# A change to a kernel

A Trainium2 kernel in raw Bass. Each change is traced through the code before it is run; then its result is given, and at the end why.

## The inputs

From the reference program:

~~~python
D_MODEL = 1024
BATCH = 1
SEQ = 1024
DEPTH = 1
HEAD_DIM = 64
N_Q_HEADS = 8
N_KV_HEADS = 2
Q_PER_KV = N_Q_HEADS // N_KV_HEADS
ATTN_WIDTH = N_Q_HEADS * HEAD_DIM
KV_WIDTH = N_KV_HEADS * HEAD_DIM
WINDOW = 128
BLOCK = 128
ROPE_THETA = 500000.0
ROT_DIM = HEAD_DIM // 4
POOL_WINDOWS = (2, 4, 8, 16)
N_POOL_GROUPS = len(POOL_WINDOWS)
POOL_WIDTH = D_MODEL - ATTN_WIDTH
POOL_GROUP_WIDTH = POOL_WIDTH // N_POOL_GROUPS
MIX_WIDTH = ATTN_WIDTH + POOL_WIDTH
IN_PROJ_WIDTH = ATTN_WIDTH + 2 * KV_WIDTH + POOL_WIDTH
D_FF = 2816
FFN_RESIDUAL_WEIGHT = 0.5
LN_EPS = 1e-5
DEEPNORM_ALPHA = (2.0 * DEPTH) ** 0.25
DEEPNORM_BETA = (8.0 * DEPTH) ** -0.25
N_SUBLAYERS = 3
ADA_WIDTH = 3 * N_SUBLAYERS * D_MODEL
NEG_INF = -1e30
kernel_name = "hymba_swa_sink_multiscale_pool_macaron_deepnorm_adaln"
_drawn_inputs = setup_inputs
def setup_inputs(seed: int = 0) -> dict:
    key = jax.random.key(seed)
    ks = jax.random.split(key, 24)
    L, D = DEPTH, D_MODEL
    def nrm(k, shape, scale):
        return jax.random.normal(k, shape, jnp.float32) * scale
    v_cols = jnp.ones((IN_PROJ_WIDTH,), jnp.float32).at[
        ATTN_WIDTH + KV_WIDTH:ATTN_WIDTH + 2 * KV_WIDTH].set(DEEPNORM_BETA)
    return {
        "x": nrm(ks[0], (BATCH, SEQ, D), 1.0),
        "c": nrm(ks[1], (BATCH, D), 1.0),
        "w_ada": nrm(ks[2], (L, D, ADA_WIDTH), 0.1 * D ** -0.5),
        "b_ada": nrm(ks[3], (L, ADA_WIDTH), 0.01),
        "ffn1_w1": nrm(ks[4], (L, D, D_FF), D ** -0.5),
        "ffn1_w3": nrm(ks[5], (L, D, D_FF), D ** -0.5),
        "ffn1_w2": nrm(ks[6], (L, D_FF, D), DEEPNORM_BETA * D_FF ** -0.5),
        "ln1_g": 1.0 + nrm(ks[7], (L, D), 0.05),
        "ln1_b": nrm(ks[8], (L, D), 0.05),
        "w_in": nrm(ks[9], (L, D, IN_PROJ_WIDTH), D ** -0.5) * v_cols,
        "b_in": nrm(ks[10], (L, IN_PROJ_WIDTH), 0.01),
        "attn_sinks": nrm(ks[11], (L, N_Q_HEADS), 0.5),
        "w_pool": nrm(ks[12], (L, N_POOL_GROUPS, POOL_GROUP_WIDTH, POOL_GROUP_WIDTH), POOL_GROUP_WIDTH ** -0.5),
        "pool_scale": 1.0 + nrm(ks[13], (L, POOL_WIDTH), 0.1),
        "w_out": nrm(ks[14], (L, MIX_WIDTH, D), DEEPNORM_BETA * MIX_WIDTH ** -0.5),
        "b_out": nrm(ks[15], (L, D), 0.01),
        "ln2_g": 1.0 + nrm(ks[16], (L, D), 0.05),
        "ln2_b": nrm(ks[17], (L, D), 0.05),
        "ffn2_w1": nrm(ks[18], (L, D, D_FF), D ** -0.5),
        "ffn2_w3": nrm(ks[19], (L, D, D_FF), D ** -0.5),
        "ffn2_w2": nrm(ks[20], (L, D_FF, D), DEEPNORM_BETA * D_FF ** -0.5),
        "ln3_g": 1.0 + nrm(ks[21], (L, D), 0.05),
        "ln3_b": nrm(ks[22], (L, D), 0.05),
    }
def setup_inputs(seed=0):
    import zlib
    import numpy as np
    out = dict(_drawn_inputs(seed))
    spreads = {}
    factors = {'b_ada': 8.0, 'b_in': 21.408, 'attn_sinks': 30.059, 'b_out': 7.036}
    for name, (base, spread) in spreads.items():
        noise = np.random.default_rng([zlib.crc32(name.encode()), seed]).standard_normal(out[name].shape)
        drawn = base * np.exp(spread * noise) if base else spread * noise
        out[name] = __import__('jax').numpy.asarray(drawn.astype(out[name].dtype))
    for name, factor in factors.items():
        out[name] = (out[name] * factor).astype(out[name].dtype)
    return out
~~~

## The kernel

This version passes the check below. Parts that the changes do not touch are left out, as marked.

~~~python
import concourse.bass as bass
from concourse import mybir
from contextlib import ExitStack
P = 128
D = 1024
S = 1024
H = 512
KC = D // P
FF = 2816
ITER = FF // (2 * P)
HEAD = 64
NH = 8
WIN = (2, 4, 8, 16)
PAD = 16
ALPHA = 2.0 ** 0.25
EPS = 1e-5
# ... lines 17 to 21 left out
MIX0 = 2 * ITER
ADA_EARLY = 2
ADA_UNITS = NVEC - ADA_EARLY
V_BADA, V_LN, V_BOUT, V_BIN, V_PS = 0, 72, 120, 128, 138
NV = 142
C_A, C_B, C_AG, C_AB, C_GATE, C_N = 0, 8, 16, 24, 32, 40
# ... lines 28 to 32 left out
NZ = 10
OUT0 = 2 * NZ
OUT_DMAS = 3
def pair_dmas(n):
    if n < MIX0 or n >= PAIR0[1]:
        return 2
    m = 2 * (n - MIX0)
    if m < OUT0:
        return sum(Z_DMAS[Z_ORDER[m // NZ][m % NZ + j][0]] for j in range(2))
# ... lines 42 to 47 stand in the diff
def layer(nc, t, o_out):
    f32, f32r, u32 = mybir.dt.float32, mybir.dt.float32r, mybir.dt.uint32
    ALU, ACT, AX = mybir.AluOpType, mybir.ActivationFunctionType, mybir.AxisListType
# ... lines 51 to 60 left out
    u_hi = at("u_hi", [P, KC, S], f32r)
    u_lo = at("u_lo", [P, KC, S], f32r)
    acc = at("acc", [P, KC, S], f32)
    w_raw = [at(f"w_raw{s}", [P, 2, KC, P], f32) for s in range(2)]
    w_hi = [at(f"w_hi{s}", [P, 2, KC, P], f32r) for s in range(2)]
    w_lo = [at(f"w_lo{s}", [P, 2, KC, P], f32r) for s in range(2)]
    hid = at("hid", [P, 4, PAD + H], f32)
    scratch = at("scratch", [P, 3, D], f32)
    ident = at("ident", [P, P], f32)
    ones = at("ones", [P, P], f32)
    mean_w = at("mean_w", [P, P], f32)
    vec = at("vec", [P, NV], f32)
    mods = at("mods", [P, NVEC * KC], f32)
    coef = at("coef", [P, 4 * C_N], f32)
# ... lines 75 to 77 left out
    var_eps = small[:, 4:8]
# ... lines 79 to 110 left out
    with ctx:
        ps = ctx.enter_context(nc.psum_tensor("ps", [P, 8, H], f32))
        def sem(name):
            return ctx.enter_context(nc.semaphore(name))
# ... lines 115 to 125 left out
        ab_done, silu_ok, g_ok, gh_ok, gl_ok = (sem(n) for n in ("ab_done", "silu_ok", "g_ok", "gh_ok", "gl_ok"))
        f_done, f_used = sem("f_done"), sem("f_used")
        ada_tile = [sem("ada_tile0"), sem("ada_tile1")]
        ada_acc, ada_red = sem("ada_acc"), sem("ada_red")
        ln_sum, ln_mean, ln_cent, ln_sq, sq_used = (sem(n) for n in ("ln_sum", "ln_mean", "ln_cent", "ln_sq", "sq_used"))
        ln_var, ln_veps, ln_rstd, ln_diag, ln_bc, ln_t = (sem(n) for n in ("ln_var", "ln_veps", "ln_rstd", "ln_diag", "ln_bc", "ln_t"))
        u32_ok, uh_ok, ul_ok, acc_ok = (sem(n) for n in ("u32_ok", "uh_ok", "ul_ok", "acc_ok"))
        z_done, z_used, o_used = sem("z_done"), sem("z_used"), sem("o_used")
        sink_in, tab_in, rope_in, mask_ok, sink_ok = sem("sink_in"), sem("tab_in"), sem("rope_in"), sem("mask_ok"), sem("sink_ok")
        shuf_ok, rope_s, rope_c, rope_ok = sem("shuf_ok"), sem("rope_s"), sem("rope_c"), sem("rope_ok")
        v_t, v_ok = sem("v_t"), sem("v_ok")
        pad_ok, win_ok, diff_ok, carry_ok = sem("pad_ok"), sem("win_ok"), sem("diff_ok"), sem("carry_ok")
        pool_done, ph_ok, pl_ok = sem("pool_done"), sem("ph_ok"), sem("pl_ok")
# ... lines 139 to 145 stand in the diff
        def new_input(st, c):
            if st == 0:
                return acc[:, c, tok(1)]
            return x_u32[:, c % 2] if st == 1 else scratch[:, 1 + c % 2, 0:H]
# ... lines 150 to 152 left out
        def load_ffn_pair(sp, f, i, j):
            for a, w in enumerate((w1[f], w3[f])):
                src = w.rearrange("(k p) n -> p k n", p=P)[:, :, bass.ds(i * (2 * P) + j * P, P)]
                sp.dma_start(w_raw[j][:, a], src).then_inc(raw_in[j], 16)
        def load_w2(sp, f, i):
            src = w2[f].rearrange("(m j p) n -> m p j n", p=P, j=2)[bass.ds(i, 1)]
            sp.dma_start(w2_raw[:, :, :], src.rearrange("m p j n -> (m p) j n")).then_inc(w2_in, 16)
        def load_mix_pair(sp, n):
            for j in range(2):
                m = 2 * (n - MIX0) + j
                dst = w_raw[n % 2][:, j]
                if m < OUT0:
                    kind, c = Z_ORDER[m // NZ][m % NZ]
                    src = t["w_in"].rearrange("(k p) n -> p k n", p=P)
# ... lines 167 to 173 left out
                else:
                    col = (m - OUT0) % KC * P
                    wo = t["w_out"][:, col:col + P]
                    for a in range(2):
                        src = wo[a * 4 * HEAD:(a + 1) * 4 * HEAD].rearrange("(c d) n -> d c n", d=HEAD)
# ... lines 179 to 183 left out
        def _(sp):
# ... lines 185 to 210 left out
            for n in range(MIX0 + 2, PAIR0[1]):
                sp.wait_ge(wl_ok, n - 1)
                load_mix_pair(sp, n)
            for j in range(2):
                sp.wait_ge(wl_ok, PAIR0[1] + j - 1)
                load_ffn_pair(sp, 1, 0, j)
            sp.wait_ge(yl_ok, 16)
            sp.wait_ge(pl_ok, 8)
            load_w2(sp, 1, 0)
            with sp.Fori(0, ITER - 1) as i:
# ... lines 221 to 227 stand in the diff
                sp.wait_ge(stored[s], 16 * (2 * KC // 4))
        @block.gpsimd
        def _(pool):
            pool.memset(ident[:, :], 0.0).then_inc(small_ok, 1)
            pool.memset(ones[:, :], 1.0).then_inc(small_ok, 1)
            pool.memset(mean_w[:, :], 1.0 / D).then_inc(small_ok, 1)
# ... lines 234 to 271 left out
        def split_product(pe, out, w_h, w_l, x_h, x_l, start, stop):
            pe.matmul(out, w_h, x_h, start=start, stop=False)
            pe.matmul(out, w_h, x_l, start=False, stop=False)
# ... lines 275 to 295 stand in the diff
                    pe.wait_ge(w2l_ok, 2 * (ITER * f + i) + 2)
                for d in range(d0, d1):
                    above(pe, f_used, 2 * KC * (ITER * f + i) + KC * h + d - 1)
                    out = ps[:, 4 + d % 2]
                    for j in range(2):
                        mm = split_product(pe, out, w2_hi[:, j, d * P:(d + 1) * P], w2_lo[:, j, d * P:(d + 1) * P],
                                           g_hi[:, h, j], g_lo[:, h, j], j == 0, j == 1)
                    mm.then_inc(f_done, 1)
            def ada_reduce(i):
                pe.wait_ge(ada_acc, KC * i + KC)
                for c in range(KC):
# ... lines 307 to 313 stand in the diff
                for b in range(4):
                    mm = pe.matmul(ps[:, 7, b:b + 1], scratch[:, 0, H + b * P:H + (b + 1) * P], mean_w[:, 0:1], start=True, stop=True)
                mm.then_inc(ln_var, 1)
            def spread(s):
                pe.wait_ge(ln_diag, s + 1)
                pe.matmul(ps[:, 7], ones[:, :], scratch[:, 1, 0:H], start=True, stop=True).then_inc(ln_bc, 1)
            pe.wait_ge(const_ok, 1)
            pe.wait_ge(c_in, 16)
            pe.transpose(ps[:, 3, 0:KC], c_rows[:, :], ident[0:KC, 0:KC]).then_inc(c_tr, 1)
# ... lines 323 to 325 left out
            def x_transpose(r):
                h, c = r // KC, r % KC
                above(pe, ul_ok, r - 3)
                for b in range(4):
                    mm = pe.transpose(ps[:, 4 + r % 4, b * P:(b + 1) * P], x_nat[:, 4 * h + b, c * P:(c + 1) * P], ident[:, :])
                mm.then_inc(x_tr, 1)
            for v in (1, 0):
                pe.wait_ge(early_acc[v], KC)
                for c in range(KC):
                    mm = pe.matmul(ps[:, 3, v * KC + c:v * KC + c + 1], acc[:, v, c * P:(c + 1) * P], ones[:, 0:1], start=True, stop=True)
            mm.then_inc(mod0_ps, 1)
# ... lines 337 to 340 left out
            def ffn(f):
                if f == 0:
                    def more_x(r0, r1):
# ... lines 344 to 350 stand in the diff
                    up(0, 0, 1, 1)
                    ada_reduce(0)
# ... lines 353 to 362 stand in the diff
                def steady(i, ada):
                    up(f, i, 0, 0)
                    up(f, i, 1, 0)
                    down(f, i - 1, 1)
# ... lines 367 to 374 left out
                with pe.Fori(ADA_UNITS if f == 0 else 1, ITER - 1) as i:
                    steady(i, False)
                i, s = ITER - 1, 4 * f
# ... lines 378 to 403 stand in the diff
                    mm = pe.transpose(ps[:, 4 + 2 * h, b * P:(b + 1) * P], v_tr[:, b * P:(b + 1) * P], ident[:, :])
                mm.then_inc(v_t, 1)
            def scores(n):
# ... lines 407 to 411 left out
                for c in range(4):
                    out = ps[:, 2 + c // 2, c % 2 * 2 * P:(c % 2 + 1) * 2 * P]
                    k0, out = (0, out[:, P:]) if b == 0 else ((b - 1) * P, out)
                    mm = pe.matmul(out, q_sb[rows, c, q0:q0 + P], k_sb[rows, k0:(b + 1) * P], start=True, stop=True)
                mm.then_inc(sc_done, 1)
            def transposes(n):
                pe.wait_ge(prob_ok, n + 1)
                for c in range(4):
                    mm = pe.transpose(ps[:, 4, c * P:(c + 1) * P], probs[:, c], ident[:, :])
                mm.then_inc(t_done, 1)
            def values(n):
# ... lines 423 to 426 left out
                mm = pe.matmul(ps[:, 5], v_sb[:, b], pt[:, 0], start=True, stop=(b == 0))
                if b > 0:
                    mm = pe.matmul(ps[:, 5], v_sb[:, b - 1], pt[:, 1], start=False, stop=True)
                mm.then_inc(pv_done, 1)
            def pool_mix(r):
                pe.wait_ge(diff_ok, r + 1)
                pe.wait_ge(tab_in, 32)
# ... lines 434 to 456 stand in the diff
                    v_transposes(1)
                if 1 <= s <= 8:
# ... lines 459 to 471 left out
                if s >= 1:
                    values(7 + s)
# ... lines 474 to 482 stand in the diff
                    spread(2)
            ffn(1)
# ... lines 485 to 498 stand in the diff
        @block.scalar
        def _(act):
            def w_split(n, slot, landed, used):
                if used is not None:
                    act.wait_ge(*used)
                act.wait_ge(raw_in[slot], landed)
                act.activation(w_hi[slot][:, :, :, :], w_raw[slot][:, :, :, :], ACT.Copy).then_inc(wh_ok, 1)
            def w2_split(f, i):
                above(act, f_done, 2 * KC * (ITER * f + i))
                act.wait_ge(w2_in, 16 * (ITER * f + i + 1))
                for j in range(2):
                    act.activation(w2_hi[:, j], w2_raw[:, j], ACT.Copy).then_inc(w2h_ok, 1)
            def silu(f, i, j, h):
                e = 4 * (ITER * f + i) + 2 * h + j
                act.wait_ge(ab_done, 2 * e + 1)
                act.activation(hid[:, j, 0:H], ps[:, 2 * j], ACT.Silu).then_inc(silu_ok, 1)
            def gate_hi(f, i, j, h):
                e = 4 * (ITER * f + i) + 2 * h + j
# ... lines 517 to 543 stand in the diff
                    (1, 4, t["b_in"][:, 512:IN_W], 6), (1, 10, t["pool_scale"], 4)]
            for r, row, src, n in rows:
                act.dma_start(vec_rows[r][row:row + n, :], src.rearrange("a (n p) -> (a n) p", p=P)).then_inc(vec_in, 16)
            for a in range(2):
                src = t["b_in"][:, a * 256:(a + 1) * 256].rearrange("a (c d) -> (a c) d", d=HEAD)
                act.dma_start(vec_rows[1][0:4, a * HEAD:(a + 1) * HEAD], src).then_inc(vec_in, 16)
# ... lines 550 to 553 left out
            def ffn(f):
                st, s = 4 * f, 4 * f - 1
                last = ITER - 1
                if f == 0:
# ... lines 558 to 560 left out
                    for c in range(KC):
                        input_hi(1, c)
                        if c == 3:
                            silu(0, 0, 0, 0)
                            gate_hi(0, 0, 0, 0)
                    w2_split(0, 0)
                else:
                    silu(1, 0, 0, 0)
                    gate_hi(1, 0, 0, 0)
                    w2_split(1, 0)
                    squares(3)
                silu(f, 0, 1, 0)
                gate_hi(f, 0, 1, 0)
# ... lines 574 to 579 stand in the diff
                        gate_hi(f, i, j, 1)
                        w_split(None, j, raw_count(PAIR0[f] + j) + 32 * (i + 1),
                                (ab_done, 8 * (ITER * f + i) + 6 + 2 * j))
# ... lines 583 to 589 left out
                with act.Fori(1, last) as i:
                    steady(i)
                for j in range(2):
# ... lines 593 to 603 stand in the diff
                    w_split(MIX0 + 1, 1, raw_count(MIX0 + 1), (ab_done, 8 * last + 8))
            ffn(0)
            def next_pair(m):
                n = MIX0 + m // 2 + 2
                w_split(n, n % 2, raw_count(n), (z_done, m + 1))
            def drain(m):
                h = m // NZ
                kind, c = Z_ORDER[h][m % NZ]
                act.wait_ge(z_done, m + 1)
# ... lines 613 to 644 left out
            def attn_hi(n):
                b, rows = n // 2, slice(n % 2 * HEAD, (n % 2 + 1) * HEAD)
                act.wait_ge(pv_done, n + 1)
                act.activation(u_hi[rows, 0:4, b * P:(b + 1) * P], ps[rows, 5].rearrange("p (c q) -> p c q", c=4), ACT.Copy).then_inc(yh_ok, 1)
            def pool_hi(r):
                h, g = r // 4, r % 4
                act.wait_ge(pool_done, r + 1)
                act.activation(u_hi[:, 4 + g, tok(h)], ps[:, 7], ACT.Copy, scale=vec[:, V_PS + g:V_PS + g + 1]).then_inc(ph_ok, 1)
            for c in range(KC):
                input_hi(2, c)
# ... lines 655 to 660 stand in the diff
            next_pair(3)
            v_store(0)
# ... lines 663 to 669 left out
                    drain(7)
                    next_pair(7)
# ... lines 672 to 677 stand in the diff
                    exps(s)
                drain(NZ + s)
# ... lines 680 to 697 left out
            squares(2)
            next_pair(OUT0 + KC + 1)
            next_pair(OUT0 + KC + 3)
            for c in range(KC):
# ... lines 702 to 714 stand in the diff
            def w_low(slot, n):
                dve.wait_ge(wh_ok, n + 1)
                dve.tensor_tensor(w_lo[slot][:, :, :, :], w_raw[slot][:, :, :, :], w_hi[slot][:, :, :, :].bitcast(f),
                                  ALU.subtract).then_inc(wl_ok, 1)
            def w2_low(f_, i):
                for j in range(2):
                    dve.wait_ge(w2h_ok, 2 * (ITER * f_ + i) + j + 1)
                    dve.tensor_tensor(w2_lo[:, j], w2_raw[:, j], w2_hi[:, j].bitcast(f), ALU.subtract).then_inc(w2l_ok, 1)
            def gated(f_, i, j, h):
                e = 4 * (ITER * f_ + i) + 2 * h + j
                dve.wait_ge(silu_ok, e + 1)
                dve.wait_ge(ab_done, 2 * e + 2)
                above(dve, gl_ok, e - 1)
# ... lines 728 to 734 stand in the diff
                    dve.wait_ge(f_done, q + 1)
# ... lines 736 to 741 stand in the diff
                    above(dve, ada_red, i)
                    dve.tensor_scalar(scratch[:, 2], scratch[:, k % 2], c_act[:, k:k + 1], None, ALU.mult).then_inc(ada_acc, 1)
                else:
                    dve.wait_ge(ada_acc, KC * i + k)
                    dve.scalar_tensor_tensor(scratch[:, 2], scratch[:, k % 2], c_act[:, k:k + 1], scratch[:, 2],
                                             ALU.mult, ALU.add).then_inc(ada_acc, 1)
# ... lines 748 to 756 left out
            def coefs(st):
                cf = C_N * st
# ... lines 759 to 768 left out
                if st == 1:
                    bias = vec[:, V_BOUT:V_BOUT + KC]
                    coef_op(dve.tensor_tensor, small[:, 56:64], gate, bias, ALU.mult)
                    coef_op(dve.tensor_tensor, ab, ab, small[:, 56:64], ALU.add)
                else:
                    coef_op(dve.tensor_scalar, gate, gate, 0.5, None, ALU.mult)
# ... lines 775 to 826 stand in the diff
                    low(KC - 1)
            dve.wait_ge(cact_ok, 1)
            for v in (1, 0):
                for k in range(KC):
                    dve.wait_ge(ada_in[v * KC + k], 16)
                    if k == 0:
                        dve.tensor_scalar(acc[:, v], ada_sb[v][:, k], c_act[:, k:k + 1], None, ALU.mult).then_inc(early_acc[v], 1)
                    else:
                        dve.wait_ge(early_acc[v], k)
                        dve.scalar_tensor_tensor(acc[:, v], ada_sb[v][:, k], c_act[:, k:k + 1], acc[:, v],
                                                 ALU.mult, ALU.add).then_inc(early_acc[v], 1)
            dve.wait_ge(vec_t, 2)
            dve.tensor_copy(vec[:, :], ps[:, 2, 0:NV]).then_inc(vec_ok, 1)
# ... lines 840 to 847 left out
            def ffn(f_):
                last = ITER - 1
                if f_ == 0:
# ... lines 851 to 868 left out
                    ada_store(0)
                    dve.wait_ge(mod_ok, 2)
# ... lines 871 to 885 stand in the diff
                    if ada:
                        for k in range(6, KC):
                            ada_step(i, k)
                    gated(f_, i, 1, 1)
# ... lines 890 to 917 left out
                with dve.Fori(ADA_UNITS if f_ == 0 else 1, last) as i:
                    steady(i, False)
                s = 4 * f_
                gated(f_, last, 0, 0)
# ... lines 922 to 958 stand in the diff
                dve.wait_ge(rope_in, 32 * (h + 1))
                tmp = hid[:, r % 2, 0:H]
                above(dve, rope_ok, r - 1)
# ... lines 962 to 965 left out
                dve.tensor_tensor(tmp, tmp, rope[:, 1], ALU.mult).then_inc(rope_s, 1)
# ... lines 967 to 976 left out
            def windows(r):
# ... lines 978 to 981 left out
                n, src = 1, x
# ... lines 983 to 1035 left out
            def masked_t(n):
                dve.wait_ge(t_done, n + 1)
                above(dve, pv_done, n)
                for a in range(2):
                    dve.tensor_tensor(pt[:, a], ps[:, 4].rearrange("p (c q) -> p c q", c=4),
                                      own_t[:, a].unsqueeze(1).broadcast_to([P, 4, P]), ALU.mult).then_inc(pt_ok, 1)
            def attn_low(n):
                b, rows = n // 2, slice(n % 2 * HEAD, (n % 2 + 1) * HEAD)
                dve.wait_ge(yh_ok, n + 1)
                dve.tensor_tensor(u_lo[rows, 0:4, b * P:(b + 1) * P], ps[rows, 5].rearrange("p (c q) -> p c q", c=4),
                                  u_hi[rows, 0:4, b * P:(b + 1) * P].bitcast(f), ALU.subtract).then_inc(yl_ok, 1)
# ... lines 1047 to 1054 stand in the diff
            dve.wait_ge(f_used, 2 * KC * ITER)
            total(1)
            dve.memset(pool_in[:, :, 0:PAD], 0.0).then_inc(pad_ok, 1)
# ... lines 1058 to 1095 left out
            for s in range(9):
# ... lines 1097 to 1105 left out
                if s < 7 and s % 2 == 0:
                    next_pair(OUT0 + 1 + s)
                if s >= 5:
                    pool_low(s - 1)
                    if s < 8:
# ... lines 1111 to 1120 stand in the diff
            deviation(2)
            diagonal(2)
            out_residual(OUT0 + KC + 3)
            next_pair(OUT0 + KC + 3)
            input_chunks(4, 0, 3)
            out_residual(OUT0 + KC + 4)
            input_chunks(4, 3, 6)
            out_residual(OUT0 + KC + 5)
            next_pair(OUT0 + KC + 5)
            input_chunks(4, 6, KC)
# ... lines 1131 to 1144 stand in the diff
    import numpy as np
    rot = HEAD // 4
# ... lines 1147 to 1171 left out
~~~

## The check

Each version is built for the chip and then run in the instruction-level simulator with its race detector on. The run must end, and the outputs must be finite and agree with the reference within bounds. A version can fail by a data race, a semaphore race, a deadlock, NaN or inf, wrong values, a read of memory that it has not written, or a refusal by the build. The simulator fills memory that was never written with NaN and refuses most reads of bytes that still belong to an earlier tile.

## Change 1, to the kernel above

~~~diff
--- before.py
+++ after.py
@@ -42,6 +42,8 @@
     return 2 * OUT_DMAS
 def raw_count(n):
     return 16 * sum(pair_dmas(x) for x in range(n % 2, n + 1, 2))
+def sum_count(s):
+    return (KC - 1) * (s + 1) if s < 1 else (KC - 1) * s + 1
 def above(eng, sem, n):
     if not isinstance(n, int) or n > 0:
         eng.wait_ge(sem, n)
@@ -139,7 +141,8 @@
         sc_done, prev_ok, sel_ok, max_ok, neg_ok, sd_ok = (sem(n) for n in ("sc_done", "prev_ok", "sel_ok", "max_ok", "neg_ok", "sd_ok"))
         exp_ok, den_ok, rec_ok, prob_ok = sem("exp_ok"), sem("den_ok"), sem("rec_ok"), sem("prob_ok")
         t_done, pt_ok, pv_done, yh_ok, yl_ok = (sem(n) for n in ("t_done", "pt_ok", "pv_done", "yh_ok", "yl_ok"))
-        fin_ok, fin_t, fin_sb = sem("fin_ok"), sem("fin_t"), sem("fin_sb")
+        fin_ok, fin_t = sem("fin_ok"), sem("fin_t")
+        fin_sb = [sem("fin_sb0"), sem("fin_sb1")]
         stored = [sem(f"stored{i}") for i in range(4)]
         def tok(h):
             return slice(h * H, (h + 1) * H)
@@ -221,7 +224,7 @@
                 prefetch(1, i)
             for r in range(2 * KC):
                 h, c = r // KC, r % KC
-                sp.wait_ge(fin_sb, r + 1)
+                sp.wait_ge(fin_sb[r % 2], r // 2 + 1)
                 dst = o_out[h * H:(h + 1) * H, c * P:(c + 1) * P].rearrange("(b p) n -> p b n", p=P)
                 sp.dma_start(dst, w_raw[0][:, r % 4 // 2, 4 * (r % 2):4 * (r % 2) + 4]).then_inc(stored[r % 4], 16)
             for s in range(4):
@@ -275,21 +278,34 @@
             return pe.matmul(out, w_l, x_h, start=False, stop=stop)
         @block.tensor
         def _(pe):
-            def chunk_product(out, slot, a, h, stage=None):
+            def chunk_product(out, slot, a, h, inside=None):
                 for k in range(KC):
-                    if stage is not None:
-                        pe.wait_ge(ul_ok, KC * stage + k + 1)
                     mm = split_product(pe, out, w_hi[slot][:, a, k], w_lo[slot][:, a, k],
                                        u_hi[:, k, tok(h)], u_lo[:, k, tok(h)], k == 0, k == KC - 1)
+                    if inside and k in inside:
+                        inside[k]()
                 return mm
-            def up(f, i, j, h, stage=None, between=None):
+            def staged_product(out, slot, h, stage, done, inside=None):
+                for k in range(KC):
+                    pe.wait_ge(ul_ok, KC * stage + k + 1)
+                    for a in range(2):
+                        mm = split_product(pe, ps[:, out + a], w_hi[slot][:, a, k], w_lo[slot][:, a, k],
+                                           u_hi[:, k, tok(h)], u_lo[:, k, tok(h)], k == 0, k == KC - 1)
+                        if k == KC - 1:
+                            mm.then_inc(done, 1)
+                    if inside and k in inside:
+                        inside[k]()
+            def up(f, i, j, h, stage=None, between=None, inside=None):
                 e = 4 * (ITER * f + i) + 2 * h + j
                 pe.wait_ge(wl_ok, PAIR0[f] + 2 * i + j + 1)
                 above(pe, g_ok, e - 1)
-                chunk_product(ps[:, 2 * j], j, 0, h, stage).then_inc(ab_done, 1)
+                if stage is not None:
+                    staged_product(2 * j, j, h, stage, ab_done, inside)
+                    return
+                chunk_product(ps[:, 2 * j], j, 0, h).then_inc(ab_done, 1)
                 if between:
                     between()
-                chunk_product(ps[:, 2 * j + 1], j, 1, h).then_inc(ab_done, 1)
+                chunk_product(ps[:, 2 * j + 1], j, 1, h, inside).then_inc(ab_done, 1)
             def down(f, i, h, d0=0, d1=KC):
                 if d0 == 0:
                     pe.wait_ge(gl_ok, 4 * (ITER * f + i) + 2 * h + 2)
@@ -307,7 +323,7 @@
                     mm = pe.matmul(ps[:, 6, c:c + 1], scratch[:, 2, c * P:(c + 1) * P], ones[:, 0:1], start=True, stop=True)
                 mm.then_inc(ada_red, 1)
             def mean(s):
-                pe.wait_ge(ln_sum, s + 1)
+                pe.wait_ge(ln_sum, sum_count(s))
                 pe.matmul(ps[:, 6], mean_w[:, :], scratch[:, 0, 0:H], start=True, stop=True).then_inc(ln_mean, 1)
             def variance(s):
                 pe.wait_ge(sq_used, KC * (s + 1))
@@ -344,7 +360,8 @@
                         pe.wait_ge(x_in1, 16)
                         for r in range(r0, r1):
                             x_transpose(r)
-                    up(0, 0, 0, 0, stage=0, between=lambda: more_x(KC, KC + 4))
+                    up(0, 0, 0, 0, stage=0)
+                    more_x(KC, KC + 4)
                     up(0, 0, 1, 0, between=lambda: more_x(KC + 4, KC + 6))
                     more_x(KC + 6, 2 * KC)
                     up(0, 0, 0, 1, stage=1)
@@ -353,10 +370,8 @@
                     down(0, 0, 0)
                 else:
                     pe.wait_ge(o_used, 2 * KC)
-                    up(1, 0, 0, 0, stage=4)
-                    mean(3)
-                    up(1, 0, 1, 0, between=lambda: variance(3))
-                    spread(3)
+                    up(1, 0, 0, 0, stage=4, inside={0: lambda: mean(3)})
+                    up(1, 0, 1, 0, between=lambda: variance(3), inside={4: lambda: spread(3)})
                     down(1, 0, 0)
                     up(1, 0, 0, 1, stage=5)
                     up(1, 0, 1, 1)
@@ -378,26 +393,27 @@
                 up(f, i, 0, 0)
                 up(f, i, 1, 0)
                 down(f, i - 1, 1)
-                up(f, i, 0, 1)
-                down(f, i, 0)
-                up(f, i, 1, 1, between=lambda: mean(s))
+                up(f, i, 0, 1, between=lambda: down(f, i, 0), inside={2: lambda: mean(s)})
+                up(f, i, 1, 1)
+                variance(s)
                 down(f, i, 1, 0, 2)
-                variance(s)
-                down(f, i, 1, 2, 5)
                 spread(s)
-                down(f, i, 1, 5, KC)
+                down(f, i, 1, 2, KC)
             ffn(0)
-            def project(m, stage=None):
+            def project(m, stage=None, inside=None):
                 if m < 2:
                     pe.wait_ge(g_ok, 4 * ITER)
                 elif m - 2 < OUT0:
-                    pe.wait_ge(z_used, m - 1)
+                    pe.wait_ge(z_used, m - 1 + (stage is not None))
                 else:
                     pe.wait_ge(o_used, m - 1 - OUT0)
                 if m % 2 == 0:
                     pe.wait_ge(wl_ok, MIX0 + m // 2 + 1)
                 h = m // NZ if m < OUT0 else (m - OUT0) // KC
-                chunk_product(ps[:, m % 2], m // 2 % 2, m % 2, h, stage).then_inc(z_done, 1)
+                if stage is not None:
+                    staged_product(0, m // 2 % 2, h, stage, z_done)
+                else:
+                    chunk_product(ps[:, m % 2], m // 2 % 2, m % 2, h, inside).then_inc(z_done, 1)
             def v_transposes(h):
                 pe.wait_ge(z_used, NZ * h + 2)
                 for b in range(4):
@@ -434,23 +450,25 @@
                 above(pe, pl_ok, r)
                 pe.matmul(ps[:, 7], w_pool[:, r % 4], hid[:, 2 + r % 2, PAD:], start=True, stop=True).then_inc(pool_done, 1)
             project(0, stage=2)
-            project(1)
-            mean(1)
-            for m in range(2, 5):
-                project(m)
-                if m == 3:
-                    v_transposes(0)
+            project(2, inside={3: lambda: mean(1)})
+            project(3)
+            v_transposes(0)
+            project(4)
+            project(5)
             variance(1)
-            project(5)
+            project(6)
             spread(1)
-            for m in range(6, NZ):
+            for m in range(7, NZ):
                 project(m)
             for s in range(NZ):
                 if 1 <= s <= 8:
                     transposes(s - 1)
                 if s < 8:
                     scores(s)
-                project(NZ + s, stage=3 if s == 0 else None)
+                if s == 0:
+                    project(NZ, stage=3)
+                elif s > 1:
+                    project(NZ + s)
                 if s < 4:
                     pool_mix(s)
                 if s == 3:
@@ -474,9 +492,7 @@
             pe.wait_ge(yl_ok, 16)
             pe.wait_ge(pl_ok, 8)
             for m in range(KC):
-                project(OUT0 + KC + m)
-                if m == 0:
-                    mean(2)
+                project(OUT0 + KC + m, inside={0: lambda: mean(2)} if m == 0 else None)
                 if m == 2:
                     variance(2)
                 if m == 3:
@@ -485,14 +501,22 @@
             def finish(r):
                 h, c = r // KC, r % KC
                 pe.wait_ge(fin_ok, r + 1)
-                above(pe, fin_sb, r - 1)
+                above(pe, fin_sb[r % 2], r // 2)
                 for b in range(4):
                     mm = pe.transpose(ps[:, r % 2, b * P:(b + 1) * P], acc[:, c, h * H + b * P:h * H + (b + 1) * P], ident[:, :])
                 mm.then_inc(fin_t, 1)
-            for r in range(KC):
+            pe.wait_ge(g_ok, 8 * ITER)
+            for r in range(4):
                 finish(r)
             mean(5)
-            variance(5)
+            for r in range(4, KC):
+                finish(r)
+            for c in range(KC):
+                pe.wait_ge(ln_sq, KC * 5 + c + 1)
+                for b in range(4):
+                    mm = pe.matmul(ps[:, 2 + b, 0:1], scratch[:, 1 + c % 2, H + b * P:H + (b + 1) * P], mean_w[:, 0:1],
+                                   start=(c == 0), stop=(c == KC - 1))
+                mm.then_inc(sq_used, 1)
             spread(5)
             for r in range(KC, 2 * KC):
                 finish(r)
@@ -517,27 +541,41 @@
                 act.wait_ge(g_ok, e + 1)
                 above(act, f_done, 2 * KC * (ITER * f + i - 1) + KC * h + KC)
                 act.activation(g_hi[:, h, j], hid[:, 2 + j, 0:H], ACT.Copy).then_inc(gh_ok, 1)
-            def squares(s):
+            def squares(s, c0=0, c1=KC):
                 h = s % 2
-                for c in range(KC):
+                for c in range(c0, c1):
                     act.wait_ge(ln_cent, KC * s + c + 1)
                     if c >= 2:
                         act.wait_ge(sq_used, KC * s + c - 1)
                     act.activation(scratch[:, 1 + c % 2, H:], acc[:, c, tok(h)], ACT.Square).then_inc(ln_sq, 1)
             def input_hi(st, c):
                 h, n, cf = st % 2, KC * st + c, C_N * (st // 2)
-                act.wait_ge(u32_ok, n + 1)
                 if st < 2:
+                    act.wait_ge(u32_ok, n + 1)
                     act.activation(acc[:, c, tok(h)], ps[:, 4 + (KC * h + c) % 4], ACT.Copy, scale=ALPHA).then_inc(acc_ok, 1)
-                else:
+                    act.activation(u_hi[:, c, tok(h)], new_input(st, c), ACT.Copy).then_inc(uh_ok, 1)
+                    return
+                a, b = (coef[:, cf + x + c:cf + x + c + 1] for x in (C_A, C_B))
+                act.wait_ge(ln_t, n - 2 * KC + 1)
+                act.wait_ge(ul_ok, n - 1)
+                act.activation(new_input(st, c), acc[:, c, tok(h)], ACT.Identity, bias=b, scale=a).then_inc(u32_ok, 1)
+                act.activation(u_hi[:, c, tok(h)], acc[:, c, tok(h)], ACT.Identity, bias=b, scale=a).then_inc(uh_ok, 1)
+            def keep(st, c0=0, c1=KC):
+                h, cf = st % 2, C_N * (st // 2)
+                for c in range(c0, c1):
+                    act.wait_ge(uh_ok, KC * st + c + 1)
                     act.activation(acc[:, c, tok(h)], acc[:, c, tok(h)], ACT.Identity, bias=coef[:, cf + C_AB + c:cf + C_AB + c + 1],
                                    scale=coef[:, cf + C_AG + c:cf + C_AG + c + 1]).then_inc(acc_ok, 1)
-                act.activation(u_hi[:, c, tok(h)], new_input(st, c), ACT.Copy).then_inc(uh_ok, 1)
+            def affine(h, c):
+                s = 4 + h
+                g, b = (vec[:, V_LN + (4 + v) * KC + c:V_LN + (4 + v) * KC + c + 1] for v in range(2))
+                act.wait_ge(ln_t, KC * s + c + 1)
+                act.activation(acc[:, c, tok(h)], acc[:, c, tok(h)], ACT.Identity, bias=b, scale=g).then_inc(fin_ok, 1)
             def finish(r):
                 act.wait_ge(fin_t, r + 1)
                 above(act, stored[r % 4], 16 * (r // 4))
                 act.activation(w_raw[0][:, r % 4 // 2, 4 * (r % 2):4 * (r % 2) + 4], ps[:, r % 2].rearrange("p (b n) -> p b n", b=4),
-                               ACT.Copy).then_inc(fin_sb, 1)
+                               ACT.Copy).then_inc(fin_sb[r % 2], 1)
             act.dma_start(c_rows[:, :], t["c"].rearrange("a (n p) -> (a n) p", p=P)).then_inc(c_in, 16)
             rows = [(0, 0, t["b_ada"], 72), (0, 72, t["ln1_g"], 8), (0, 80, t["ln1_b"], 8), (0, 88, t["ln2_g"], 8),
                     (0, 96, t["ln2_b"], 8), (0, 104, t["ln3_g"], 8), (0, 112, t["ln3_b"], 8), (0, 120, t["b_out"], 8),
@@ -574,6 +612,7 @@
                 if f == 1:
                     for c in range(KC):
                         input_hi(5, c)
+                    keep(5)
                 def half1(i):
                     for j in range(2):
                         silu(f, i, j, 1)
@@ -593,11 +632,12 @@
                     silu(f, last, j, 0)
                     gate_hi(f, last, j, 0)
                 w2_split(f, last)
+                squares(4 * f, 0, 4)
                 silu(f, last, 0, 1)
                 gate_hi(f, last, 0, 1)
                 if f == 0:
                     w_split(MIX0, 0, raw_count(MIX0), (ab_done, 8 * last + 6))
-                squares(4 * f)
+                squares(4 * f, 4, KC)
                 silu(f, last, 1, 1)
                 gate_hi(f, last, 1, 1)
                 if f == 0:
@@ -655,6 +695,7 @@
             drain(0)
             drain(1)
             next_pair(1)
+            keep(2)
             squares(1)
             drain(2)
             drain(3)
@@ -672,6 +713,7 @@
             drain(8)
             drain(9)
             next_pair(9)
+            keep(3)
             for s in range(NZ):
                 if s < 8:
                     before_scores(s)
@@ -702,13 +744,24 @@
                 input_hi(4, c)
                 if c == 3:
                     next_pair(OUT0 + KC + 5)
+            keep(4)
             next_pair(OUT0 + KC + 7)
             ffn(1)
-            for r in range(KC):
+            for c in range(KC):
+                affine(0, c)
+            for r in range(0, 4, 2):
                 finish(r)
-            squares(5)
-            for r in range(KC, 2 * KC):
-                finish(r)
+            for c in range(KC):
+                act.wait_ge(ln_cent, KC * 5 + c + 1)
+                act.wait_ge(sq_used, KC * 5 + c - 1)
+                act.activation(scratch[:, 1 + c % 2, H:], acc[:, c, tok(1)], ACT.Square).then_inc(ln_sq, 1)
+                if c % 4 == 3:
+                    finish(4 + c // 4 * 2)
+            affine(1, 0)
+            for c in range(1, KC):
+                affine(1, c)
+                if c % 2 == 1:
+                    finish(KC + c - 1)
         @block.vector
         def _(dve):
             f = f32
@@ -728,7 +781,16 @@
                 dve.tensor_tensor(hid[:, 2 + j, 0:H], hid[:, j, 0:H], ps[:, 2 * j + 1], ALU.mult).then_inc(g_ok, 1)
                 dve.wait_ge(gh_ok, e + 1)
                 dve.tensor_tensor(g_lo[:, h, j], hid[:, 2 + j, 0:H], g_hi[:, h, j].bitcast(f), ALU.subtract).then_inc(gl_ok, 1)
-            def residual(f_, i, h, d0=0, d1=KC):
+            def add_total(s, d, used):
+                if d == 0:
+                    return
+                dve.wait_ge(*used)
+                own = sum_count(s - 1) if s else 0
+                first = scratch[:, 0, 0:H] if d > 1 else acc[:, 0, tok(s % 2)]
+                above(dve, ln_mean, s)
+                above(dve, ln_sum, own + d - 1)
+                dve.tensor_tensor(scratch[:, 0, 0:H], first, acc[:, d, tok(s % 2)], ALU.add).then_inc(ln_sum, 1)
+            def residual(f_, i, h, d0=0, d1=KC, s=None):
                 cf = C_N * (0 if f_ == 0 else 2) + C_GATE
                 for d in range(d0, d1):
                     q = 2 * KC * (ITER * f_ + i) + KC * h + d
@@ -736,6 +798,8 @@
                     above(dve, f_used, q + 1 - KC)
                     dve.scalar_tensor_tensor(acc[:, d, tok(h)], ps[:, 4 + d % 2], coef[:, cf + d:cf + d + 1], acc[:, d, tok(h)],
                                              ALU.mult, ALU.add).then_inc(f_used, 1)
+                    if s is not None:
+                        add_total(s, d, (f_used, q + 1))
             def ada_step(i, k):
                 dve.wait_ge(ada_tile[k % 2], 16 * (4 * i + k // 2 + 1))
                 if k == 0:
@@ -775,52 +839,53 @@
             def total(s):
                 h = s % 2
                 dve.tensor_reduce(scratch[:, 0, 0:H], acc[:, :, tok(h)].rearrange("p c n -> p n c"), AX.X, ALU.add).then_inc(ln_sum, 1)
-            def centre(s):
+            def add_square(s, c):
+                sq, sq_sum = scratch[:, 1 + c % 2, H:], scratch[:, 0, H:]
+                dve.wait_ge(ln_sq, KC * s + c + 1)
+                if c == 0:
+                    dve.tensor_copy(sq_sum, sq).then_inc(sq_used, 1)
+                else:
+                    dve.wait_ge(sq_used, KC * s + c)
+                    dve.tensor_tensor(sq_sum, sq_sum, sq, ALU.add).then_inc(sq_used, 1)
+            def centre(s, c0=0, c1=KC, sums=True):
                 h = s % 2
                 dve.wait_ge(ln_mean, s + 1)
-                sq_sum = scratch[:, 0, H:]
-                def add_square(c):
-                    dve.wait_ge(ln_sq, KC * s + c + 1)
-                    sq = scratch[:, 1 + c % 2, H:]
-                    if c == 0:
-                        dve.tensor_copy(sq_sum, sq).then_inc(sq_used, 1)
-                    else:
-                        dve.wait_ge(sq_used, KC * s + c)
-                        dve.tensor_tensor(sq_sum, sq_sum, sq, ALU.add).then_inc(sq_used, 1)
-                for c in range(KC):
+                for c in range(c0, c1):
                     dve.tensor_tensor(acc[:, c, tok(h)], acc[:, c, tok(h)], ps[:, 6], ALU.subtract).then_inc(ln_cent, 1)
-                    if c >= 2:
-                        add_square(c - 2)
-                add_square(KC - 2)
-                add_square(KC - 1)
+                    if c >= 2 and sums:
+                        add_square(s, c - 2)
+                if c1 == KC and sums:
+                    add_square(s, KC - 2)
+                    add_square(s, KC - 1)
             def deviation(s):
                 dve.wait_ge(ln_var, s + 1)
-                dve.tensor_scalar(var_eps, ps[:, 7, 0:4], EPS, None, ALU.add).then_inc(ln_veps, 1)
+                var = ps[:, 7, 0:4] if s < 5 else ps[:, 2:6, 0]
+                dve.tensor_scalar(var_eps, var, EPS, None, ALU.add).then_inc(ln_veps, 1)
             def diagonal(s):
                 dve.wait_ge(ln_rstd, s + 1)
                 dve.tensor_tensor(scratch[:, 1, 0:H].rearrange("p (b n) -> p b n", b=4),
                                   ident[:, :].unsqueeze(1).broadcast_to([P, 4, P]),
                                   rstd.unsqueeze(2).broadcast_to([P, 4, P]), ALU.mult).then_inc(ln_diag, 1)
-            def input_chunks(st, c0=0, c1=KC, tail=True):
+            def normal(s, c):
+                if c == 0:
+                    dve.wait_ge(ln_bc, s + 1)
+                src = acc[:, c, tok(s % 2)]
+                dve.tensor_tensor(src, src, ps[:, 7], ALU.mult).then_inc(ln_t, 1)
+            def input_chunks(st, c0=0, c1=KC):
                 h, cf = st % 2, C_N * (st // 2)
                 def low(c):
                     dve.wait_ge(uh_ok, KC * st + c + 1)
+                    dve.wait_ge(u32_ok, KC * st + c + 1)
                     dve.tensor_tensor(u_lo[:, c, tok(h)], new_input(st, c), u_hi[:, c, tok(h)].bitcast(f),
                                       ALU.subtract).then_inc(ul_ok, 1)
                 for c in range(c0, c1):
-                    a, b = (coef[:, cf + x + c:cf + x + c + 1] for x in (C_A, C_B))
                     if st < 2:
+                        a, b = (coef[:, cf + x + c:cf + x + c + 1] for x in (C_A, C_B))
                         dve.wait_ge(x_tr, KC * st + c + 1)
-                        src = ps[:, 4 + (KC * h + c) % 4]
+                        above(dve, ul_ok, KC * st + c - 1)
+                        dve.tensor_scalar(new_input(st, c), ps[:, 4 + (KC * h + c) % 4], a, b, ALU.mult, ALU.add).then_inc(u32_ok, 1)
                     else:
-                        s = st - 2
-                        if c == 0:
-                            dve.wait_ge(ln_bc, s + 1)
-                        src = acc[:, c, tok(h)]
-                        dve.tensor_tensor(src, src, ps[:, 7], ALU.mult).then_inc(ln_t, 1)
-                        dve.wait_ge(ln_t, KC * s + c + 1)
-                    above(dve, ul_ok, KC * st + c - 1)
-                    dve.tensor_scalar(new_input(st, c), src, a, b, ALU.mult, ALU.add).then_inc(u32_ok, 1)
+                        normal(st - 2, c)
                     if c >= 1:
                         low(c - 1)
                 if c1 == KC:
@@ -871,15 +936,21 @@
                     coef_op(dve.tensor_scalar, coef[:, C_GATE:C_GATE + KC], mods[:, 2 * KC:3 * KC], 1.0, None, ALU.add)
                     coef_op(dve.tensor_scalar, coef[:, C_GATE:C_GATE + KC], coef[:, C_GATE:C_GATE + KC], 0.5, None, ALU.mult)
                 else:
-                    total(3)
+                    centre(3, 0, 4)
                     gated(1, 0, 0, 0)
                     w2_low(1, 0)
-                    centre(3)
+                    centre(3, 4, KC)
                     deviation(3)
                     diagonal(3)
                     gated(1, 0, 1, 0)
-                    input_chunks(5)
-                    residual(1, 0, 0)
+                    input_chunks(5, 0, 2)
+                    dve.wait_ge(acc_ok, KC * 5)
+                    for c in range(KC):
+                        residual(1, 0, 0, c, c + 1)
+                        if c % 2 == 1 and c < 6:
+                            input_chunks(5, c // 2 + 2, c // 2 + 3)
+                    input_chunks(5, 5, KC)
+                    dve.wait_ge(acc_ok, KC * 6)
                 def half1(i, ada=False):
                     gated(f_, i, 0, 1)
                     w_low(0, PAIR0[f_] + 2 * i + 2)
@@ -922,37 +993,29 @@
                 gated(f_, last, 1, 0)
                 residual(f_, last - 1, 1)
                 w2_low(f_, last)
+                residual(f_, last, 0, s=s)
+                centre(s, 0, 4)
                 gated(f_, last, 0, 1)
-                if f_ == 0:
-                    w_low(0, MIX0)
-                residual(f_, last, 0)
-                dve.wait_ge(f_used, 2 * KC * (ITER * f_ + last) + KC)
-                total(s)
-                centre(s)
+                centre(s, 4, KC)
                 gated(f_, last, 1, 1)
-                residual(f_, last, 1, 0, 2)
+                residual(f_, last, 1, 0, 1)
                 deviation(s)
                 diagonal(s)
-                residual(f_, last, 1, 2, 5)
                 if f_ == 0:
+                    residual(0, last, 1, 1, 4)
+                    w_low(0, MIX0)
+                    for c in range(4, KC):
+                        residual(0, last, 1, c, c + 1)
+                        input_chunks(2, c - 4, c - 3)
                     w_low(1, MIX0 + 1)
-                    input_chunks(2, 0, 3)
-                    residual(0, last, 1, 5, KC)
-                    input_chunks(2, 3, KC)
+                    input_chunks(2, 4, KC)
                 else:
-                    last_chunks(0, 0, 3)
-                    residual(1, last, 1, 5, KC)
-                    last_chunks(0, 3, KC)
-            def last_chunks(h, c0, c1):
-                s = 4 + h
-                for c in range(c0, c1):
-                    if c == 0:
-                        dve.wait_ge(ln_bc, s + 1)
-                    g, b = (vec[:, V_LN + (4 + v) * KC + c:V_LN + (4 + v) * KC + c + 1] for v in range(2))
-                    src = acc[:, c, tok(h)]
-                    dve.tensor_tensor(src, src, ps[:, 7], ALU.mult).then_inc(ln_t, 1)
-                    dve.wait_ge(ln_t, KC * s + c + 1)
-                    dve.tensor_scalar(src, src, g, b, ALU.mult, ALU.add).then_inc(fin_ok, 1)
+                    residual(1, last, 1, 1, 3, s=5)
+                    for c in range(3, KC):
+                        residual(1, last, 1, c, c + 1, s=5)
+                        normal(4, c - 3)
+                    for c in range(KC - 3, KC):
+                        normal(4, c)
             ffn(0)
             def rotate(r, x):
                 h = r // 5
@@ -1047,8 +1110,10 @@
             def out_residual(m):
                 d, h = (m - OUT0) % KC, (m - OUT0) // KC
                 dve.wait_ge(z_done, m + 1)
+                dve.wait_ge(acc_ok, KC * (3 + h))
                 dve.scalar_tensor_tensor(acc[:, d, tok(h)], ps[:, m % 2], coef[:, C_N + C_GATE + d:C_N + C_GATE + d + 1],
                                          acc[:, d, tok(h)], ALU.mult, ALU.add).then_inc(o_used, 1)
+                add_total(2 + h, d, (o_used, m - OUT0 + 1))
             def next_pair(m):
                 n = MIX0 + m // 2 + 2
                 w_low(n % 2, n)
@@ -1111,10 +1176,9 @@
                         windows(s)
                 if s >= 1:
                     attn_low(7 + s)
-            dve.wait_ge(o_used, KC)
-            total(2)
+            centre(2, 0, 4)
             out_residual(OUT0 + KC)
-            centre(2)
+            centre(2, 4, KC)
             out_residual(OUT0 + KC + 1)
             next_pair(OUT0 + KC + 1)
             out_residual(OUT0 + KC + 2)
@@ -1131,14 +1195,24 @@
             out_residual(OUT0 + KC + 6)
             out_residual(OUT0 + KC + 7)
             next_pair(OUT0 + KC + 7)
-            dve.wait_ge(o_used, 2 * KC)
             ffn(1)
-            dve.wait_ge(f_used, 4 * KC * ITER)
-            total(5)
-            centre(5)
+            def finish(r):
+                dve.wait_ge(fin_t, r + 1)
+                above(dve, stored[r % 4], 16 * (r // 4))
+                dve.tensor_copy(w_raw[0][:, r % 4 // 2, 4 * (r % 2):4 * (r % 2) + 4],
+                                ps[:, r % 2].rearrange("p (b n) -> p b n", b=4)).then_inc(fin_sb[r % 2], 1)
+            for r in (1, 3):
+                finish(r)
+            centre(5, 0, KC, sums=False)
+            for r in (5, 7):
+                finish(r)
             deviation(5)
             diagonal(5)
-            last_chunks(1, 0, KC)
+            for c in range(KC):
+                normal(5, c)
+                if c >= 3 and c % 2 == 1:
+                    finish(KC + c - 2)
+            finish(2 * KC - 1)
 _PARAMS = ["w_ada", "b_ada", "ffn1_w1", "ffn1_w3", "ffn1_w2", "ln1_g", "ln1_b", "w_in", "b_in", "attn_sinks", "w_pool",
            "pool_scale", "w_out", "b_out", "ln2_g", "ln2_b", "ffn2_w1", "ffn2_w3", "ffn2_w2", "ln3_g", "ln3_b"]
 def _tables():
~~~

### Trace

1. The hunks in order:
 - `sum_count` is new and sets `ln_sum` targets.
 - `fin_sb` splits into two semaphores; the `sp` store loop waits on `fin_sb[r % 2]`.
 - PE: `staged_product` fills two banks per k; `up` takes `inside`; `mean` waits on `sum_count(s)`.
 - PE: `ffn(0)` start, `ffn(1)` start and the last FFN iteration are reordered; `project` and its order change; m=11 merges with m=10.
 - PE tail: `g_ok` wait, `finish` split, and `variance(5)` replaced by matmuls into column 0 of banks 2 to 5.
 - ACT: `squares` takes ranges; `input_hi` computes the affine itself; `keep`, `affine` and a new tail appear.
 - DVE: `add_total`, `add_square`, `centre`, `deviation`, `normal`, `input_chunks`, residual order, and a new tail with odd `finish`.

2. `ln_sum` counts. Does each `mean(s)` target match? `add_total` returns at d=0 and adds 1 for d=1..7, so s=0 gives 7. `total(1)` adds 1, giving 8 = `sum_count(1)`. Then s=2, 3, 4, 5 give 15, 22, 29, 36; the formula 7s+1 gives the same. At d=1, `above(dve, ln_mean, s)` holds the overwrite of `scratch[:, 0, 0:H]` until the previous mean has read it, and `wait_ge(*used)` covers the residual just written. Closed.

3. `staged_product` banks. `project(0, stage=2)` fills banks 0 and 1 and increments `z_done` twice, in m order, since the skill's TensorE page has matmuls complete in program order. The two groups have separate banks, so one `start` does not clear the other. For m=10 the wait is `z_used >= 10`, freeing both banks (m=8 and m=9). The loop skips s=1, so m=11 is not repeated; m=12 waits for `z_used >= 11`. Closed.

4. Last FFN iteration with f=0, a cycle? PE runs `up(f,i,0,1)` with `down(f,i,0)` between the chunks and `mean(0)` after k=2 of the second. `mean(0)` needs `ln_sum` 7, from DVE `residual(f_, last, 0, s=s)`, which needs only the eight `f_done` of that `down`. DVE then does `centre(s, 0, 4)`: at c=2 it needs square 0 and at c=3 square 1. ACT's `squares(4 * f, 0, 4)` provides them; its c=2 waits for `sq_used` 1, its c=3 for 2. Both are supplied. The second half runs through `gated(f_, last, 0, 1)`, whose `ab_done` PE issues after the mean. `variance(0)` waits for `sq_used` 8, available before `gated(f_, last, 1, 1)`. Down d=0,1 precede `spread`, and DVE drains d=0 before `deviation`; down d=2 follows `spread` and needs residual 0 only. No cycle.

5. `input_hi` for st ≥ 2. Who writes `scratch[:, 1 + c % 2, 0:H]`? ACT now does, after `ln_t` at n-15, meaning `normal(st-2, c)` has completed, which itself followed `ln_bc` and so the read of the diagonal. The slot's former reader is `low(n-2)`, closed by `act.wait_ge(ul_ok, n - 1)`. `low` waits on both `uh_ok` and `u32_ok`. `keep` rewrites `acc` after `uh_ok`; residual adds are held by `acc_ok` 24, 32, 40 and 48, matching stages 2, 3, 4 and 5. Closed.

6. Start of `ffn(1)`. `mean(3)` needs `ln_sum` 22, complete after `out_residual(OUT0 + KC + 7)`. `centre(3, 4, KC)` follows `gated(1, 0, 0, 0)`, while ACT does `squares(3)` after `gate_hi` and `w2_split`. `variance(3)` needs `sq_used` 32 and `spread(3)` needs the diagonal, which DVE writes before `gated(1, 0, 1, 0)`. The residuals wait for `acc_ok` 40, given by ACT's `keep(4)` before ACT enters `ffn(1)`. No cycle.

7. Tail, PSUM. Banks 0 to 3 are free after `pe.wait_ge(g_ok, 8 * ITER)`. Banks 4 and 5 are free once `mean(5)` passes `ln_sum` 36, which comes after the last residual read. The four accumulations lie in four banks, so `start=(c == 0)` clears none of the others. Closed.

8. Tail, `sq_used` now has two producers, DVE for s ≤ 4 and PE for s=5. Can a wait be met by the wrong one? `variance(4)` waited for 40, so all DVE increments preceded `ln_var` 5 and DVE's `deviation(4)`. PE's first new increment follows `ln_sq` 41, after the first subtraction of `centre(5)`. ACT waits for 39, 40, 41 upward; c=2 waits for 41, PE's first increment. The order holds.

9. Tail, `deviation(5)`. Its first line is still `dve.wait_ge(ln_var, s + 1)`, so 6 is needed. Who raises `ln_var`? `variance(s)` ends with `mm.then_inc(ln_var, 1)`, once per call. Calls now are: the end of `ffn(0)` with s=0; `variance(1)` among the projections; `variance(2)` at m=2; `variance(3)` at the start of `ffn(1)`; and `variance(s)` with s=4 at its end. That makes 5. The sixth call, `variance(5)`, is deleted. Its replacement ends each c with `mm.then_inc(sq_used, 1)` and is followed directly by `spread(5)`; no line in it raises `ln_var`.

10. Could an unprinted line raise `ln_var`? The unprinted lines are unchanged, and the old version's six calls met targets 1 to 6 exactly. An extra increment would have let some `deviation` through early in the passing code. So the count stays at 5.

11. Following it: DVE stops at `deviation(5)`. `var_eps` for s=5 is not written and `diagonal(5)` is not issued. PE's `spread(5)` waits for `ln_diag` 6 for ever. ACT's `affine(1, 0)` waits for `ln_t` 41, which only `normal(5, 0)` gives, after `ln_bc` 6. `sp` waits for the second half's `fin_sb`. No engine can raise `ln_var`, so the stop is certain on every schedule.

12. Tail before that point. ACT finishes r=0, 2, then 4, 6 among the squares; DVE finishes 1, 3, then 5, 7 after `centre`. PE's r=2 waits for `fin_sb[0]` 1 and r=3 for `fin_sb[1]` 1; ACT and DVE supply these from transposes 0 and 1. Staging reuse is guarded by `stored[r % 4]`. The run reaches `deviation(5)`.

13. Weighing: the sums, banks, staging slots and two-producer `sq_used` all close on printed waits. The one fault is certain: `ln_var` ends at 5 while DVE waits for 6, because the replacement for `variance(5)` signals only `sq_used`. No earlier race was found. The forecast is a hang in the second half of the final normalisation.

Verdict before the run: it deadlocks (chance of passing: 3 in 100).

### Result

The version deadlocked.

~~~text
DeadlockException: Deadlock detected!
simulate(): machine quiescent with 45 timeline(s) still parked — deadlock:
  core 0 I-3338: parked on SemWait { wait: SyncWait { sync_type: semaphore, id: 155, ant_name: Some("sq_used"), wait_mode: sem_ge_imm, wait_value: Some(32), wait_reg: None }, receive_overhead_ns: 29 }
  core 0 I-454: parked on SemWait { wait: SyncWait { sync_type: semaphore, id: 157, ant_name: Some("ln_veps"), wait_mode: sem_ge_imm, wait_value: Some(4), wait_reg: None }, receive_overhead_ns: 35 }
~~~

## Trying a fix

The message parks `variance(3)` on `sq_used` 32 and another line on `ln_veps` 4, so neither `deviation(3)` nor the tail was reached. DVE's new `centre(3, 0, 4)` reaches `add_square(3, 0)`, which waits for `ln_sq` 25. ACT gives that in `squares(3)`, after `gate_hi(1, 0, 0, 0)`, which waits for `gated(1, 0, 0, 0)`, next on DVE: a cycle. ACT must square chunks 0 to 3 first, as in the last iteration. Two later stops need mending. Step 9's missing `ln_var` 6 can ride on the last variance matmul, since ACT's highest `sq_used` wait is 46. PE's `finish(6)` waits for `fin_sb[0]` 3, ACT's `finish(4)`, which follows a wait for `sq_used` 41 that PE gives later; `finish(4)` after square 1 breaks that.

~~~diff
--- before.py
+++ after.py
@@ -517,5 +517,5 @@
                     mm = pe.matmul(ps[:, 2 + b, 0:1], scratch[:, 1 + c % 2, H + b * P:H + (b + 1) * P], mean_w[:, 0:1],
                                    start=(c == 0), stop=(c == KC - 1))
-                mm.then_inc(sq_used, 1)
+                mm.then_inc(ln_var if c == KC - 1 else sq_used, 1)
             spread(5)
             for r in range(KC, 2 * KC):
@@ -604,8 +604,9 @@
                     w2_split(0, 0)
                 else:
+                    squares(3, 0, 4)
                     silu(1, 0, 0, 0)
                     gate_hi(1, 0, 0, 0)
                     w2_split(1, 0)
-                    squares(3)
+                    squares(3, 4, KC)
                 silu(f, 0, 1, 0)
                 gate_hi(f, 0, 1, 0)
@@ -756,5 +757,5 @@
                 act.wait_ge(sq_used, KC * 5 + c - 1)
                 act.activation(scratch[:, 1 + c % 2, H:], acc[:, c, tok(1)], ACT.Square).then_inc(ln_sq, 1)
-                if c % 4 == 3:
+                if c % 4 == 1:
                     finish(4 + c // 4 * 2)
             affine(1, 0)
~~~

Squares 0 to 3 need only `mean(3)` and DVE's first centring, so `gated(1, 0, 0, 0)` is reached. In the tail `finish(4)` releases PE's `finish(6)` before any wait for `sq_used` 41, and `finish(6)` comes after square 5, when PE has passed it. `ln_var` reaches 6 after all four banks are complete. The risk is a race or semaphore fault in the tail, which has not yet run, or one resting on a left-out line. Chance of passing: 82 in 100.

The patched version passed the check.

The run confirms that the three edits together end the stops; it tested none alone, so neither tail fault is proven by a run. It was not run on a chip. The patch cures the fault and keeps the change, but ACT's first `silu` and `gate_hi` of `ffn(1)` now stand behind four squares. "ACT must square chunks 0 to 3 first" overstates: `centre(3, 0, 4)` needs squares 0 and 1 alone.

## Why change 1 failed

A wait that one engine issues ahead of a step must not depend on a step of another engine that itself waits for that step. The waits in the code decide this, with the Trainium skill's PSUM page, which makes ScalarE and VectorE queues strict FIFO, so a chip would hang too. The earlier kernel called `gated(1, 0, 0, 0)` before all of `centre(3)`.

For `deviation(5)` the rule is that a replacement must give every signal of its predecessor that some wait still needs. For PE's `finish(6)` it is again the order of waits: the old tail drained banks 0 and 1 for r=0 to 7 before `squares(5)`, so no bank release that PE needed before `variance(5)` stood behind a square.

The trace in hindsight. The outcome was reached by a wrong cause: the reported stop is at s=3, not at `deviation(5)`.

Step 6 is false: "No cycle". It placed `squares(3)` after `gate_hi` but tested only `centre(3, 4, KC)`; `centre(3, 0, 4)`, ahead of `gated(1, 0, 0, 0)`, already needs `ln_sq` 25.

Step 11 is false: "DVE stops at `deviation(5)`"; it stops inside `centre(3, 0, 4)`. Step 12 is false: "The run reaches `deviation(5)`". It also missed the tail cycle through PE's `finish(6)`, which the patched version breaks with `c % 4 == 1`. Step 13 is false: "The one fault"; the printed lines hold three, the cycle at s=3 first.

Steps 9 and 10 decided the forecast. Their five `ln_var` increments against a wait for 6 are a real later fault by the printed lines, not reached by the failing run; the patched version gives the sixth.

To carry over. When a change splits a loop and moves its first part ahead of another step on one engine, list the waits nested in that part and check that the engine answering them does not first wait for the step now behind it.
